# A change to a kernel

A Trainium2 kernel in raw Bass. Each change is traced through the code before it is run; then its result is given, and at the end why.

## The inputs

From the reference program:

~~~python
D_MODEL = 1024
BATCH = 1
SEQ = 512
DEPTH = 2
N_MEM = 256
NORM_EPS = 1e-6
NEG_INF = -1e30
ATTN_BLOCK = 128
LRU_WIDTH = 1024
LRU_BLOCKS = 16
LRU_BLOCK_DIM = LRU_WIDTH // LRU_BLOCKS
CONV_WIDTH = 4
LRU_C = 8.0
LRU_A_MIN = 0.9
LRU_A_MAX = 0.999
DIL_GROUPS = ((128, 1), (512, 4), (2048, 16))
DIL_HEADS = 4
DIL_HEAD_DIM = 128
DIL_WIDTH = DIL_HEADS * DIL_HEAD_DIM
DIL_QKV = len(DIL_GROUPS) * DIL_WIDTH
MEM_HEADS = 4
MEM_HEAD_DIM = 64
MEM_WIDTH = MEM_HEADS * MEM_HEAD_DIM
NSA_HEADS = 16
NSA_KV_GROUPS = 2
NSA_HEADS_PER_GROUP = NSA_HEADS // NSA_KV_GROUPS
NSA_HEAD_DIM = 64
NSA_WIDTH = NSA_HEADS * NSA_HEAD_DIM
NSA_KV = NSA_KV_GROUPS * NSA_HEAD_DIM
CMP_BLOCK = 32
CMP_STRIDE = 16
SLC_BLOCK = 64
SLC_TOP_N = 8
WIN_SIZE = 512
PHI_HIDDEN = 256
SEL_FORCE = 1e6
N_EVEN = (DEPTH + 1) // 2
N_ODD = DEPTH // 2
HAWK_IN_SPLITS = (LRU_WIDTH, LRU_WIDTH, DIL_QKV, DIL_QKV, DIL_QKV, DIL_WIDTH, MEM_WIDTH, MEM_WIDTH)
HAWK_IN = sum(HAWK_IN_SPLITS)
MEM_LEN = 256
def setup_inputs(seed=0):
    out = dict(first_inputs(seed))
    for name, value in second_inputs(seed + 1).items():
        if name != "x":
            out[name + "_2"] = value
    return out
def setup_inputs(seed=0):
    import zlib
    import numpy as np
    out = dict(_drawn_inputs(seed))
    spreads = {}
    factors = {'hawk_norm': 5.693,
     'hawk_gate_a_b': 8.0,
     'hawk_gate_x_b': 8.0,
     'hawk_mem_norm': 8.0,
     'nsa_norm': 7.273,
     'nsa_pe_k': 8.0,
     'nsa_pe_v': 2.949,
     'nsa_mem_norm': 8.0,
     'mem_2': 3.609,
     'lambda_q1_2': 4.649,
     'lambda_k1_2': 4.924,
     'lambda_q2_2': 8.0,
     'lambda_k2_2': 6.804,
     'diff_subln_g_2': 38.924,
     'w_mem_kv_2': 3.529,
     'w_br_mem_2': 3.528,
     'router_bias_2': 6.895}
    for name, (base, spread) in spreads.items():
        noise = np.random.default_rng([zlib.crc32(name.encode()), seed]).standard_normal(out[name].shape)
        drawn = base * np.exp(spread * noise) if base else spread * noise
        out[name] = __import__('jax').numpy.asarray(drawn.astype(out[name].dtype))
    for name, factor in factors.items():
        out[name] = (out[name] * factor).astype(out[name].dtype)
    return out
~~~

## The kernel

This version passes the check below. Parts that the changes do not touch are left out, as marked.

~~~python
import itertools
from collections import namedtuple
from contextlib import ExitStack, contextmanager
import concourse.bass as bass
import numpy as np
from concourse import mybir
F32 = mybir.dt.float32
F32R = mybir.dt.float32r
I32 = mybir.dt.int32
ALU = mybir.AluOpType
ACT = mybir.ActivationFunctionType
AX_X = mybir.AxisListType.X
P = 128
BANK = 512
SEQ = 512
TT = SEQ // P
D = 1024
# ... lines 18 to 24 left out
DIL_GROUPS, DIL_HEADS, DIL_HD = 3, 4, 128
# ... lines 26 to 29 left out
NSA_HEADS, NSA_GROUPS, NSA_HD = 16, 2, 64
CMP_BLOCK, CMP_STRIDE = 32, 16
N_CMP = (SEQ - CMP_BLOCK) // CMP_STRIDE + 1
# ... lines 33 to 40 left out
MAX_BLOCKS = N_EXPERTS + MAX_OVER
# ... lines 42 to 52 left out
    ps = ident = columns = w_slots = col = fetched = n_fetched = early = n_early = expert_fetched = router_loaded = None
# ... lines 54 to 88 left out
def as_r(ap):
    t = ap.tensor
    if t.name not in rounded_views:
        nc, offset = places[t.name]
        rounded_views[t.name] = nc.alloc_sbuf_tensor_at(f"{t.name}_r", list(t.shape), F32R, offset=offset)
    return bass.AP(rounded_views[t.name], ap.offset, ap.ap)
# ... lines 95 to 99 left out
    pe.matmul(out, as_r(left[1]), as_r(right[0]), start=start, stop=False)
    pe.matmul(out, as_r(left[0]), as_r(right[1]), start=False, stop=False)
    return pe.matmul(out, as_r(left[0]), as_r(right[0]), start=False, stop=stop)
def idle_products(pe, m, n, bank=7):
    for _ in range(n):
        pe.matmul(m.ps[:, bank * BANK:bank * BANK + P], m.ident[:, :], m.ident[:, :], start=True, stop=True)
def split(dve, hi, lo, rounded, at, done):
    dve.tensor_copy(as_r(hi), lo).then_inc(rounded, 1)
    dve.wait_ge(rounded, at)
    dve.tensor_tensor(as_r(lo), lo, as_r(hi).bitcast(F32), ALU.subtract).then_inc(done, 1)
# ... lines 110 to 116 left out
def start_first(sp, m, loads):
    for i, (dst, src) in enumerate(loads):
        sp.dma_start(dst, src).then_inc(m.early[i], 16)
    m.n_early += 1
def take_first(sp, m, loaded):
    for i in range(2):
        sp.wait_ge(m.early[i], 16 * m.n_early)
# ... lines 124 to 131 left out
def projection(nc, m, xT, jobs, ahead=False, early=False, beside=None, angles=None, rider=None):
    ps = m.ps
# ... lines 134 to 163 left out
        bank = (4 * (n % 2) + j) * BANK
        kind, col, w, first_col, toks_of = job["kind"], j * P, job["width"], 0, [j]
# ... lines 166 to 184 left out
    with stage(nc, "weights_loaded*4", "rounded", "weights_split*2", "first_loaded*2", "first_rounded", "first_split", "pair_read", "tile_ready", "tile_taken",
# ... lines 186 to 219 left out
        def _(dve):
# ... lines 221 to 244 left out
            def low_of_turned(raw, hi, scale, c, j, turn):
                dve.wait_ge(s.hi_taken, turn + j + 1)
                dve.scalar_tensor_tensor(out=as_r(raw[:, 4 * c + j, :]), in0=angles.turned[:, (turn + j) % 2, :], scalar=scale,
                                         in1=as_r(hi[:, 4 * c + j, :]).bitcast(F32), op0=ALU.mult, op1=ALU.subtract).then_inc(s.lo_taken, 1)
            def low_of_first():
                hi, lo = weight_part(m, 0)
                w = plan[0].job["width"]
                for k in range(4):
                    dve.wait_ge(s.first_rounded, k + 1)
                    dve.tensor_tensor(as_r(lo[:, k, 0:w]), lo[:, k, 0:w], as_r(hi[:, k, 0:w]).bitcast(F32),
                                      ALU.subtract).then_inc(s.first_split, 1)
# ... lines 256 to 324 left out
        def _(act):
# ... lines 326 to 332 left out
            for k in range(4):
# ... lines 334 to 336 left out
                act.activation(as_r(hi[:, k, 0:w]), lo[:, k, 0:w], ACT.Copy).then_inc(s.first_rounded, 1)
# ... lines 338 to 421 left out
def output_product(nc, m, yT, w, x, rescale=1.0, rider=None, norm=None):
# ... lines 423 to 426 left out
    with Tensors(nc) as sb, stage(nc, "weights_loaded*2", "first_loaded*2", "rounded", "y_rounded", "y_split", "first_rounded", "first_split",
                                  "weights_split", "read", "before_loaded", "before_scaled", "turned", "taken", *rider.names, *(NORM_SIGNALS if norm else ())) as (block, s):
        t_ = norm_tensors(sb) if norm else None
        before = t_.scratch[:, TT - 1, :] if norm else None
# ... lines 431 to 510 left out
        def _(act):
            w_hi, w_lo = weight_part(m, 0)
            for k in range(K):
                if k < steps[0][2]:
                    act.wait_ge(s.first_loaded[k // 2], 16)
                    act.activation(as_r(w_hi[:, k, :]), w_lo[:, k, :], ACT.Copy).then_inc(s.first_rounded, 1)
                act.activation(as_r(hi[:, k, :]), yT[k], ACT.Copy).then_inc(s.y_rounded, 1)
            if rider.act:
                rider.act(act, s)
            if norm:
                open_root(act, s, t_)
                if norm.before is not None:
                    act.wait_ge(s.before_loaded, 16)
                    act.activation(before, before, ACT.Copy, scale=rescale).then_inc(s.before_scaled, 1)
                else:
                    for t in range(TT):
                        act.activation(x[:, t, :], x[:, t, :], ACT.Copy, scale=rescale).then_inc(s.rescaled, 1)
                def take_columns(t):
                    for half in range(2):
                        act.wait_ge(s.turned, 2 * t + half + 1)
                        act.activation(norm.columns[:, 4 * half:4 * half + 4, t * P:(t + 1) * P], turned_half(t, half), ACT.Copy).then_inc(s.taken, 1)
# ... lines 532 to 539 left out
        def _(dve):
# ... lines 541 to 562 left out
            for q, (n, k0, ks) in enumerate(steps):
                w_hi, w_lo = weight_part(m, q % 2)
                for k in range(k0, k0 + ks) if n == 0 else ():
                    if q == 0:
                        dve.wait_ge(s.first_rounded, k + 1)
                        dve.tensor_tensor(as_r(w_lo[:, k, :]), w_lo[:, k, :], as_r(w_hi[:, k, :]).bitcast(F32), ALU.subtract).then_inc(s.first_split, 1)
                    dve.wait_ge(s.y_rounded, k + 1)
                    dve.tensor_tensor(as_r(yT[k]), yT[k], as_r(hi[:, k, :]).bitcast(F32), ALU.subtract).then_inc(s.y_split, 1)
# ... lines 571 to 590 left out
    return bag(pieces=running(len(u["pieces"]) for u in units),
               chunks=running(len(u["chunks"]) for u in units),
               dve_copies=running(sum(c["by"] == "dve" for c in u["chunks"]) for u in units),
               act_copies=running(sum(c["by"] == "act" for c in u["chunks"]) for u in units),
               products=running(u.get("products") is not None for u in units),
               closed=running(u["closes"] for u in units),
               scaled=running(len(u["pieces"]) if u["scales"] else 0 for u in units),
               mixed=running(len(u["pieces"]) if u["mixes"] else 0 for u in units))
def piece(mms, at, n, col, stat=0, parts=1, ready=None):
    return bag(mms=mms, at=at, n=n, col=col, stat=stat, parts=parts, ready=ready)
# ... lines 601 to 607 stand in the diff
    outs = [k for k, u in enumerate(units) if u.get("finish")]
    room = [flat(w[:, :, :]) for w in m.w_slots]
    width = 1280
    n_tables = tables["n"] if tables else 0
    quads = tables.get("build_quad") if tables else None
# ... lines 613 to 625 stand in the diff
        def e(k, p):
            return e_of[k % n_buf][:, p.col:p.col + p.n]
        def score_ap(p):
            return ps[:, p.at:p.at + p.n]
        def key_place(k, c):
            u = units[k]
            if u["kind"] == "cmp":
                return cmp_keys[:, u["quad"] % 2, :]
            return by_key[k % n_keys][:, c["dst"]:c["dst"] + c["n"]]
        def keys_left(k):
            old = k - n_keys
            if old < 0:
                return 0
            return cnt.products[old + (1 if units[old].get("products") is not None or not units[old]["chunks"] else 2)]
        def part(p, ap, i):
            size = p.n // p.parts
            return ap[:, i * size:(i + 1) * size]
# ... lines 643 to 648 stand in the diff
            elif units[old]["chunks"]:
                eng.wait_ge(s.turned, cnt.chunks[old + 1])
            else:
                eng.wait_ge(s.turned, cnt.chunks[old + 2])
# ... lines 653 to 656 left out
        def _(sp):
            for dst, src in loads:
                sp.dma_start(dst, src).then_inc(s.table_loaded, 16)
            for rows in zero_rows:
                sp.dma_start(rows.rearrange("(b p) d -> p b d", p=P),
                             zeros[:, :].unsqueeze(1).broadcast_to([P, MAX_BLOCKS, D])).then_inc(s.cleared, 16)
            if zero_rows:
                sp.wait_ge(s.cleared, 16 * len(zero_rows))
            if early:
                for place in (1, 2):
                    wait_left(sp, max(k for k in range(n_units) if k % n_buf == place))
                start_first(sp, m, early)
        @block.tensor
        def _(pe):
            def scores(k):
# ... lines 672 to 677 stand in the diff
                            mm = pe.matmul(out, left, right, start=i == 0, stop=i == len(mms) - 1)
                    mm.then_inc(s.scores_ready, 1)
            def turn(k):
                u = units[k]
# ... lines 682 to 692 left out
                for c in u["chunks"]:
                    for col, at in c["turns"]:
                        mm = pe.transpose(ps[:, at:at + P], held[:, col:col + P], m.ident[:, :])
                    mm.then_inc(s.turned, 1)
            def product(k):
# ... lines 698 to 708 left out
                if u.get("paired"):
                    products = u["products"](by_key[(k - 1) % n_keys], by_key[k % n_keys], cmp_keys)
                else:
                    products = [(slice(0, P), *p) for p in u["products"](by_key[k % n_keys], cmp_keys)]
                for n, (to, left, right, col, n_cols) in enumerate(products):
# ... lines 714 to 722 stand in the diff
                    turn(k - lag)
                if 0 <= k - lag - 1:
                    product(k - lag - 1)
        @block.vector
        def _(dve):
# ... lines 728 to 733 left out
            def scan(k):
# ... lines 735 to 738 left out
                if u["kind"] == "cmp":
                    dve.wait_ge(s.scores_ready, cnt.pieces[k + 1])
                    dve.wait_ge(s.quad_tabled, u["quad"] + 1)
# ... lines 742 to 746 left out
                elif u["kind"] == "table":
                    if u.get("head") is not None:
                        dve.wait_ge(s.tabled, u["head"] + 1)
                    for n, p in enumerate(u["pieces"]):
                        dve.wait_ge(s.scores_ready, cnt.pieces[k] + p.ready)
                        dve.tensor_tensor_reduce(e(k, p), score_ap(p), u["tables"][n], -1.0, 3.0e38, ALU.add, ALU.min,
                                                 nt[:, p.stat:p.stat + 1]).then_inc(s.scanned, 1)
                else:
                    for n, p in enumerate(u["pieces"]):
                        dve.wait_ge(s.scores_ready, cnt.pieces[k] + n + 1)
                        dve.tensor_reduce(nt[:, p.stat:p.stat + p.parts], score_ap(p).rearrange("p (a n) -> p a n", a=p.parts), AX_X,
                                          ALU.max, negate=True).then_inc(s.scanned, 1)
                if mode == "joined" and u["closes"]:
# ... lines 760 to 762 left out
                    dve.tensor_tensor(spread[:, :, :], low_top[:, :].unsqueeze(1).broadcast_to([P, 3, TT]), tops,
                                      ALU.subtract).then_inc(s.spread_found, 1)
# ... lines 765 to 785 left out
                        link(dve.tensor_reduce(tot, e(k, u["pieces"][0]).rearrange("p (a n) -> p a n", n=32), AX_X, ALU.add))
# ... lines 787 to 821 left out
        def _(act):
            def exponent(k):
# ... lines 824 to 827 left out
                for n, p in enumerate(u["pieces"]):
                    act.wait_ge(s.scanned, cnt.pieces[k] + n + 1)
                    if u["kind"] == "cmp":
# ... lines 831 to 845 left out
            def copy(k):
                for n, c in enumerate(units[k]["chunks"]):
                    if c["by"] == "act":
                        act.wait_ge(s.turned, cnt.chunks[k] + n + 1)
                        if keys_left(k):
                            act.wait_ge(s.multiplied, keys_left(k))
                        act.activation(key_place(k, c), ps[:, c["at"]:c["at"] + c["n"]], ACT.Copy).then_inc(s.copied_act, 1)
            def finish(k):
# ... lines 854 to 859 stand in the diff
                if 0 <= k - lag < n_units:
                    copy(k - lag)
                if 0 <= k - lag - 1:
                    finish(k - lag - 1)
        @block.gpsimd
        def _(pool):
            def build(head):
                if head >= tables.get("n_rows", 2):
                    pool.wait_ge(s.scanned, tables["free"](head, cnt))
                tables["build"](pool, head).then_inc(s.tabled, 1)
            def build_quad(q):
                if q >= 2:
                    pool.wait_ge(s.scanned, tables["free_quad"](q, cnt))
                quads(pool, q).then_inc(s.quad_tabled, 1)
            def scale(k):
                u = units[k]
                w = wt[:, k % n_slots, :]
                for n, p in enumerate(u["pieces"]):
                    if u["kind"] == "cmp":
# ... lines 879 to 885 left out
            if loads:
                pool.wait_ge(s.table_loaded, 16 * len(loads))
# ... lines 888 to 922 left out
def stacked_scores(out, q, k):
    return [(out, [(as_r(q), as_r(k[:, 0, :])), (as_r(q), as_r(k[:, 1, :]))])]
def memory_columns(nc, m, heads, hd, score_mms, value_of, finish, early):
    per = P // hd
    units = []
# ... lines 928 to 956 left out
    units = []
# ... lines 958 to 971 left out
def memory_heads_64(nc, m, qms, kms, vm, yT, first, early):
    column_attention(nc, m, memory_pairs(m, qms, kms, vm, gated_by(yT, first), lambda h: 1024 * (h % 2), 2048), 2, 2, 3, 3, "alone",
                     early=early, n_keys=3)
def lru_rider(sb, m, a, xa, yT, steps):
# ... lines 976 to 983 left out
    def sync(sp, s):
        sp.wait_ge(s.zeroed, 2)
# ... lines 986 to 1036 left out
        return dict(kind="G", chunks=1, width=BANK, parts=range(4), ready=ready, product=product, before=before, take=take)
# ... lines 1038 to 1067 left out
    def pool(eng, s):
        for blk in blocks:
            eng.memset(blk[:, :, :], 0.0).then_inc(s.zeroed, 1)
# ... lines 1071 to 1088 left out
        def job(name, chunks, width, kind, take, skip=0):
# ... lines 1090 to 1137 left out
def normed_columns(nc, m, x, gain, xT, mem, mem_gain, memT, rows, pieces, blank=(), start=None):
    mem_rows, mem_normed = [flat(w[:, 0:4, :]).rearrange("p (t d) -> p t d", t=MT) for w in m.w_slots]
    with Tensors(nc) as sb, stage(nc, "x_loaded*4", "mem_loaded", "zeroed", "vectors_loaded", "vectors_turned", "columned", "opened",
# ... lines 1141 to 1150 left out
        def _(sp):
            if start:
                sp.dma_start(m.ident[:, :], start["ident"]).then_inc(s.vectors_loaded, 16)
# ... lines 1154 to 1156 left out
            if start:
                sp.wait_ge(s.zeroed, 1)
# ... lines 1159 to 1165 left out
        def _(pe):
            if start:
                pe.wait_ge(s.vectors_loaded, 16 * (len(placed) + 1))
                for g in range(2):
                    pe.transpose(m.ps[:, 7 * BANK + g * P:7 * BANK + (g + 1) * P], vectors[:, g, :], m.ident[:, :]).then_inc(s.vectors_turned, 1)
# ... lines 1171 to 1189 left out
        def _(act):
# ... lines 1191 to 1205 left out
            for k in range(2 * DK):
                if k == 2:
                    act.wait_ge(s.inverted, 2)
                    for t in range(MT):
                        act.activation(mem_normed[:, t, :], mem_rows[:, t, :], ACT.Copy, scale=inv[:, TT + t:TT + t + 1]).then_inc(s.mem_scaled, 1)
                act.wait_ge(s.turned, k + 1)
                to, g, n = (xT, gain, SEQ) if k < DK else (memT, mem_gain, N_MEM)
                act.activation(as_r(to.hi[:, k % DK, :]), bank(k, n), ACT.Copy, scale=g[:, k % DK:k % DK + 1]).then_inc(s.taken, 1)
        @block.vector
        def _(dve):
            dve.memset(opened[:, :], 1.0).then_inc(s.opened, 1)
            if start:
                dve.memset(vectors[:, :, :], 0.0).then_inc(s.zeroed, 1)
# ... lines 1219 to 1233 left out
            for k in range(2 * DK):
                dve.wait_ge(s.taken, k + 1)
                to, g, n = (xT, gain, SEQ) if k < DK else (memT, mem_gain, N_MEM)
                dve.scalar_tensor_tensor(out=as_r(to.lo[:, k % DK, :]), in0=bank(k, n), scalar=g[:, k % DK:k % DK + 1],
                                         in1=as_r(to.hi[:, k % DK, :]).bitcast(F32), op0=ALU.mult, op1=ALU.subtract).then_inc(s.split, 1)
# ... lines 1239 to 1252 left out
def dilated(nc, m, a, qT, kT, v, yT, spare, early):
    slopes = alibi_slopes(DIL_GROUPS * DIL_HEADS)
    with Tensors(nc) as sb:
# ... lines 1256 to 1264 left out
        units = []
# ... lines 1266 to 1286 left out
        tables = dict(n=DIL_HEADS, build=build, free=lambda h, cnt: cnt.pieces[DIL_GROUPS * (h - 1)])
        column_attention(nc, m, units, 1, 4, 5, 6, "joined", tables, idle=(8, 3, 3), early=early,
                         loads=[(dist[:, at[g]:at[g + 1]], a[name]) for g, name in enumerate(("dist_near", "dist_by4", "dist_by16"))])
# ... lines 1290 to 1299 left out
def compress(nc, m, a, kc, vc, k_cmp, v_cmp, gates, tables):
# ... lines 1301 to 1304 left out
    with Tensors(nc) as sb, stage(nc, "w1_loaded*8", "w2_loaded", "tables_loaded", "zeroed", "embedded", "sums_ready", "sums_taken", "turned",
# ... lines 1306 to 1309 left out
        off = sb("offset", [P, 4])
# ... lines 1311 to 1314 left out
        def _(sp):
# ... lines 1316 to 1319 left out
            sp.dma_start(tables.causal[:, :], a["dist_causal"]).then_inc(s.tables_loaded, 16)
            sp.dma_start(tables.cmp_tab[:, :, :], a["dist_cmp"]).then_inc(s.tables_loaded, 16)
# ... lines 1322 to 1328 left out
        def _(pe):
            def turn(i):
                pe.wait_ge(s.sums_taken, i + 1)
                for h in range(2):
                    n = 2 * i + h
                    pe.transpose(m.ps[:, (4 + n) * BANK:(4 + n) * BANK + rows], sums[0:rows, i, h * P:(h + 1) * P],
                                 m.ident[0:rows, 0:rows]).then_inc(s.turned, 1)
# ... lines 1336 to 1352 left out
            for g in range(NSA_GROUPS):
                for h in range(2):
                    mm = pe.matmul(m.ps[0:N_CMP, BANK + g * NSA_HD:BANK + (g + 1) * NSA_HD],
                                   hid[:, 2 + h, g * N_CMP:(g + 1) * N_CMP], w2[1][:, h, :], start=h == 0, stop=h == 1)
# ... lines 1357 to 1359 left out
        def _(pool):
            pool.memset(tables.zeros[:, :], 0.0)
        @block.vector
        def _(dve):
            for t in src:
                dve.memset(t[:, :, SEQ:], 0.0).then_inc(s.zeroed, 1)
# ... lines 1366 to 1372 stand in the diff
            dve.tensor_scalar(g, g, sees_any[:, 0:1], None, ALU.mult)
            for n in range(4):
                dve.wait_ge(s.turned, n + 1)
                at = (4 + n) * BANK + n_col - 1
                dve.tensor_copy(off[:, n:n + 1], m.ps[:, at:at + 1]).then_inc(s.offset, 1)
# ... lines 1378 to 1386 stand in the diff
                                    m.ps[0:N_CMP, BANK + g * NSA_HD:BANK + (g + 1) * NSA_HD]).then_inc(s.offset, 1)
            dve.wait_ge(s.offset, 9)
        @block.scalar
        def _(act):
            for i in range(2):
                act.wait_ge(s.sums_ready, i + 1)
                act.activation(sums[0:rows, i, :], m.ps[0:rows, (2 + i) * BANK:(2 + i) * BANK + PHI], ACT.Copy).then_inc(s.sums_taken, 1)
            for n in range(4):
                act.wait_ge(s.offset, n + 1)
                blocks = m.ps[:, (4 + n) * BANK:(4 + n) * BANK + NSA_GROUPS * per_group].rearrange("p (g n) -> p g n", n=per_group)
                act.activation(hid[:, n, :].rearrange("p (g n) -> p g n", n=N_CMP), blocks[:, :, 0:N_CMP], ACT.Silu,
                               bias=off[:, n:n + 1]).then_inc(s.hidden, 1)
            act.wait_ge(s.offset, 9)
            for g in range(NSA_GROUPS):
                for i in range(2, 4):
                    act.activation(v_cmp[32 * i:32 * i + N_CMP, g, i // 2, 64 * (i % 2):64 * (i % 2) + 64],
                                   m.ps[0:N_CMP, BANK + g * NSA_HD:BANK + (g + 1) * NSA_HD], ACT.Copy)
def stack_halves(dst, per, scale=1.0):
    def hi(act, bank, c, j):
        for h in range(2):
            n = 2 * (per * c + j) + h
            ins = act.activation(as_r(dst[0:64, n, :]), bank[64 * h:64 * h + 64, :], ACT.Copy, scale=scale)
        return ins
    def low(dve, bank, c, j):
        for h in range(2):
            n = 2 * (per * c + j) + h
            ins = dve.scalar_tensor_tensor(out=as_r(dst[64:128, n, :]), in0=bank[64 * h:64 * h + 64, :], scalar=scale,
                                           in1=as_r(dst[0:64, n, :]).bitcast(F32), op0=ALU.mult, op1=ALU.subtract)
        return ins
    return bag(hi=hi, low=low)
def twice_halves(dst, per=1):
    def hi(act, bank, c, j):
        for h in range(2):
            n = 2 * (per * c + j) + h
            for to in range(2):
                ins = act.activation(as_r(dst[64 * to:64 * to + 64, n, 0, :]), bank[64 * h:64 * h + 64, :], ACT.Copy)
# ... lines 1423 to 1441 left out
def nsa_layer(nc, m, a, x, moe):
# ... lines 1443 to 1445 left out
    with Tensors(nc) as sb:
        yT = sb("nsa_yT", [P, NSA_OUT // P, SEQ])
        with Tensors(nc) as sb1:
            qs = sb1("q_stack", [P, NSA_HEADS, SEQ])
            kc, vc = (sb1(n, [P, NSA_GROUPS, SEQ + CMP_BLOCK]) for n in ("kc", "vc"))
            ks, kw = (sb1(n, [P, NSA_GROUPS, 2, SEQ]) for n in ("ks", "kw"))
            vs, vw = (sb1(n, [P, TT, NSA_GROUPS, 192]) for n in ("vs", "vw"))
            gates = sb1("gates", [P, TT, 3 * NSA_HEADS])
            qms, kms, vm = memory_rooms(m)
            with Tensors(nc) as sb2:
# ... lines 1456 to 1458 left out
                normed_columns(nc, m, x, m.col["nsa_norm"], xT, a["mem"][0], m.col["nsa_mem_norm"], memT, rows_in(qs),
                               job_pieces(keys), [vs, vw, vm])
                mem_k, mem_v, mem_q = memory_jobs(qms, kms, vm, a["nsa_w_mem_kv"][0], memT, job("qm", 1, 256, "T", None))
                ks_, kw_, qs_ = twice_halves(ks), twice_halves(kw), stack_halves(qs, 4, NSA_HD ** -0.5)
                projection(nc, m, xT, [
                    dict(keys, take=take_part([take_halves(kc, 1), take_halves(vc, 1), no_index(ks_.hi), no_index(kw_.hi)]),
                         parts=[("T", i * P, P) for i in range(4)], low=[None, None, indexed(ks_.low), indexed(kw_.low)]),
                    dict(job("vs", 1, 2 * P + 3 * NSA_HEADS, "N", take_values(vs, vw, gates)),
                         spans=[(0, NSA_COLS["vs"], P), (P, NSA_COLS["vw"], P + 3 * NSA_HEADS)]),
                    mem_k,
                    dict(job("q", 2, 512, "T", qs_.hi), low=qs_.low),
                    mem_v,
                    job("z", 2, 512, "T", take_T(yT, ACT.Silu)),
# ... lines 1472 to 1478 stand in the diff
            nsa_attention(nc, m, a, qs, ks, kw, k_cmp, vs, vw, v_cmp, gates, yT, moe, tables,
                          memory_pairs(m, qms, kms, vm, gated_by(yT, 8), lambda h: 0, 1536),
                          first_loads(m, a["nsa_w_out"][0], pieces_of(NSA_OUT // P)[0][1]))
        with Tensors(nc) as sb1:
            output_product(nc, m, [yT[:, k, :] for k in range(NSA_OUT // P)], a["nsa_w_out"][0], x, rider=tables_rider(sb1, m, a))
def alibi_slopes(n):
    return [float(v) for v in np.exp2(-8.0 * np.arange(1, n + 1) / n).astype(np.float32)]
def nsa_attention(nc, m, a, qs, ks, kw, k_cmp, vs, vw, v_cmp, gates, yT, moe, tables, memory, early):
    causal, cmp_tab, zeros = tables
    with Tensors(nc) as sb:
        rows = sb("table_rows", [P, 4, SEQ])
        quads = sb("table_quads", [P, 2, TT, 4, 32])
        units, unit_of = [], {}
        for q in range(NSA_HEADS // 4):
            g = q // 2
# ... lines 1494 to 1502 stand in the diff
                    def products(even_keys, odd_keys, cmp_keys, h0=h0, b=b, v_=v_, g=g, q=q):
                        cmp = [] if b else [(slice(0, P), v_cmp[:, g, (h0 % 4) // 2, :], cmp_keys[:, q % 2, :], 0, SEQ)]
                        sides = [[(slice(64 * i, 64 * i + 64), *p) for p in causal_products(keys, lambda j: v_[:, j, g, 64:128])]
                                 for i, keys in enumerate((even_keys, odd_keys))]
                        return cmp + [p for both in zip(*sides) for p in both]
                    for h in (h0, h0 + 1):
# ... lines 1509 to 1511 left out
                        units.append(unit(
                            "table", head=h, opens=b == 0, gate=gates[:, :, 3 * h + b + 1],
                            tables=causal_tables(rows[:, h % 4, :]),
                            pieces=causal_pieces(m, lambda out, t, h=h, k_=k_: stacked_scores(out, qs[:, h, t * P:(t + 1) * P],
# ... lines 1516 to 1518 left out
        slopes = alibi_slopes(NSA_HEADS)
        def build(pool, head):
            return pool.tensor_scalar(rows[:, head % 4, :], causal[:, :], -slopes[head], 1.0, ALU.mult, ALU.mult)
        def build_quad(pool, q):
            for n in range(4):
                ins = pool.tensor_scalar(quads[:, q % 2, :, n, :], cmp_tab[:, :, :], -slopes[4 * q + n], 1.0, ALU.mult, ALU.mult)
# ... lines 1525 to 1531 stand in the diff
    c2 = float(np.float32(np.round((2 * np.pi - c1) * 2 ** 21) / 2 ** 21))
    c3 = float(np.float32(2 * np.pi - c1 - c2))
    memT, minus_lam = m.late.memT, m.late.minus_lam
    cos, sin = m.late.angles[:, 0, :], m.late.angles[:, 1, :]
# ... lines 1536 to 1554 left out
    def turn(ks):
        def run(pe, s):
            pe.wait_ge(s.mem_loaded, 16)
            for k in ks:
                if k >= 4:
                    pe.wait_ge(s.mem_split, k - 3)
                for t in range(MT):
                    mm = pe.transpose(m.ps[:, bank_of(k) + t * P:bank_of(k) + (t + 1) * P], rows[:, t, k * P:(k + 1) * P], m.ident[:, :])
# ... lines 1563 to 1566 left out
    def mem_low(ks):
        def run(dve, s):
            for k in ks:
                dve.wait_ge(s.mem_taken, k + 1)
                dve.tensor_tensor(as_r(memT.lo[:, k, :]), m.ps[:, bank_of(k):bank_of(k) + N_MEM], as_r(memT.hi[:, k, :]).bitcast(F32),
                                  ALU.subtract).then_inc(s.mem_split, 1)
        return run
    def act(eng, s):
        for k in range(DK):
            eng.wait_ge(s.mem_turned, k + 1)
            eng.activation(as_r(memT.hi[:, k, :]), m.ps[:, bank_of(k):bank_of(k) + N_MEM], ACT.Copy).then_inc(s.mem_taken, 1)
# ... lines 1578 to 1626 left out
def diff_attention(nc, m, a, q, k, v, minus_lam, mask, early):
# ... lines 1628 to 1635 left out
    units = []
    for h in range(DA_HEADS):
# ... lines 1638 to 1640 left out
        units.append(unit("table", causal_pieces(m, score_mms(h, 1)), causal_chunks(1536, "act", "act", "act"), mixes=True,
                          tables=causal_tables(mask), products=lambda keys, cmp_keys, value=value: causal_products(keys, value),
# ... lines 1643 to 1666 left out
def merge_branches(nc, m, xT, w_gates, branches, norm, mergedT, early):
    steps = [(n, b) for n in range(2) for b in range(3)]
    pieces = []
# ... lines 1670 to 1674 left out
    with Tensors(nc) as sb, stage(nc, "weights_loaded*2", "first_loaded*2", "early_rounded", "first_split", "rounded", "y_split",
# ... lines 1676 to 1762 left out
        def _(act):
            def round_early(hi, lo):
                for k in range(4):
                    act.activation(as_r(hi[:, k, :]), lo[:, k, :], ACT.Copy).then_inc(s.early_rounded, 1)
            hi, lo = weight_part(m, 0)
            for k in (0, 2):
                act.wait_ge(s.first_loaded[k // 2], 16)
                for i in (k, k + 1):
                    act.activation(as_r(hi[:, i, :]), lo[:, i, :], ACT.Copy).then_inc(s.early_rounded, 1)
# ... lines 1772 to 1775 left out
            act.activation(as_r(chooser[:, :, :]), m.ident[0:DA_HEADS, 0:DA_HEADS].unsqueeze(2).broadcast_to([DA_HEADS, DA_HEADS, P]),
                           ACT.Copy).then_inc(s.chooser_ready, 1)
# ... lines 1778 to 1787 left out
        def _(dve):
# ... lines 1789 to 1799 left out
            def scale_heads(heads):
# ... lines 1801 to 1805 left out
                dve.wait_ge(s.normed, heads[-1] + 1)
# ... lines 1807 to 1856 left out
def round_piece(act, hi, raw, done):
    act.activation(as_r(flat(hi)), flat(raw), ACT.Copy).then_inc(done, 1)
def split_piece(dve, hi, raw, done):
    dve.tensor_tensor(as_r(flat(raw)), flat(raw), as_r(flat(hi)).bitcast(F32), ALU.subtract).then_inc(done, 1)
def route(block, s, sb, m, c, x, moe, hi, raw, fetched, first_rows, xe, picked_bank, turn_first, tail):
# ... lines 1862 to 1870 left out
    picked, place, earlier = (sb(n, [P, TT, N_EXPERTS]) for n in ("picked", "place", "earlier"))
# ... lines 1872 to 1904 left out
    def _(act):
        act.activation(lgT[:, :], logit_bank, ACT.Copy).then_inc(s.logits_out, 1)
# ... lines 1907 to 1911 left out
        for half in range(2):
            act.wait_ge(s.rows_picked, half + 1)
            act.activation(xe[:, half * 512:(half + 1) * 512], m.ps[:, (picked_bank + half) * BANK:(picked_bank + half + 1) * BANK],
                           ACT.Copy).then_inc(s.rows_taken, 1)
# ... lines 1916 to 1923 left out
    def _(dve):
# ... lines 1925 to 1947 left out
        dve.tensor_tensor(lg[:, :, :], lg[:, :, :], spread(best[:, :], N_EXPERTS), ALU.subtract).then_inc(s.centred, 1)
# ... lines 1949 to 1993 left out
        dve.tensor_copy(moe.slot[:, :], flat(slot[:, :, :])).then_inc(s.placed, 1)
        link(dve.tensor_scalar(cnt[:, 0:1], end[:, N_EXPERTS - 1:N_EXPERTS], 1.0, None, ALU.add))
        dve.tensor_copy(moe.n_late[:, :], cnt[:, 0:1]).then_inc(s.tabled, 1)
# ... lines 1997 to 2004 left out
        dve.tensor_tensor(moe.late_row[:, 0:MAX_OVER], beyond, c.number[:, 1:1 + MAX_OVER], ALU.add).then_inc(s.tabled, 1)
        dve.memset(moe.late_expert[:, MAX_OVER:], 1).then_inc(s.tabled, 1)
        dve.memset(moe.late_row[:, MAX_OVER:], SECOND_BLOCK).then_inc(s.tabled, 1)
# ... lines 2008 to 2030 left out
    after = {}
# ... lines 2032 to 2053 left out
def route_and_run_experts(nc, m, a, layer, kept, x, router, moe, raw, hi):
    F = D_FF // P
    order, room, after, uses = ring_plan()
# ... lines 2057 to 2061 left out
    with Tensors(nc) as sb, stage(nc, *names, f"loaded*{RAW_ROOMS}", *(f"first_{n}" for n in names), "first_loaded*6", "first_y_left", "x_scaled", "tail_made", "tail_turned", "tail_taken", "gathered*8", "joined", *ROUTE_SIGNALS) as (block, s):
# ... lines 2063 to 2091 left out
        def _(sp):
# ... lines 2093 to 2103 left out
            with sp.Fori(0, late) as i:
# ... lines 2105 to 2107 left out
                sp.dma_start(xe[:, :], rows_at(moe.x_rows, row)).then_inc(s.first_x_loaded, 16)
# ... lines 2109 to 2112 left out
            sp.dma_start(xe[:, :], rows_at(moe.x_rows, MAX_OVER + 2)).then_inc(s.x_loaded, 16)
# ... lines 2114 to 2116 left out
            for job in order:
                b, p = job
                if job in after:
                    if p == DOWN[0] and b + 1 < N_EXPERTS:
                        sp.wait_ge(s.x_turned, 2 * (b - 1))
                        sp.dma_start(xe[:, :], rows_at(moe.x_rows, MAX_OVER + b + 1)).then_inc(s.x_loaded, 16)
# ... lines 2123 to 2215 left out
        def _(act):
            def round_x(x, turned, at_, done):
                for half in range(2):
                    act.wait_ge(turned, at_ + (half + 1))
                    act.activation(as_r(flat(x.hi[:, 4 * half:4 * half + 4, :])), bank(x_bank + half), ACT.Copy).then_inc(done, 1)
            def silu(done):
                act.activation(sg[:, :], bank(gate_bank), ACT.Silu).then_inc(done, 1)
            def round_h(done):
                act.activation(as_r(flat(hT.hi[:, :, :])), bank(turn_bank), ACT.Copy).then_inc(done, 1)
            def take_out(done, to=ye[:, :]):
                for n in range(2):
                    act.activation(to[:, n * 512:(n + 1) * 512], bank(out_bank + n), ACT.Copy).then_inc(done, 1)
# ... lines 2228 to 2278 left out
            for b in range(1, N_EXPERTS):
# ... lines 2280 to 2286 left out
                else:
                    for n, at_bank in enumerate((7, x_bank)):
                        act.wait_ge(s.tail_turned, n + 1)
                        act.activation(kept.by_row[:, n, :], bank(at_bank), ACT.Copy).then_inc(s.tail_taken, 1)
# ... lines 2291 to 2304 left out
        def _(dve):
            def split_x(x, rounded, at_, done):
                for half in range(2):
                    dve.wait_ge(rounded, at_ + (half + 1))
                    rows = slice(4 * half, 4 * half + 4)
                    dve.tensor_tensor(as_r(flat(x.lo[:, rows, :])), bank(x_bank + half), as_r(flat(x.hi[:, rows, :])).bitcast(F32),
                                      ALU.subtract).then_inc(done, 1)
            def hidden(done):
                dve.tensor_tensor(h[:, :], sg[:, :], bank(up_bank), ALU.mult).then_inc(done, 1)
            def split_h(done):
                dve.tensor_tensor(as_r(flat(hT.lo[:, :, :])), bank(turn_bank), as_r(flat(hT.hi[:, :, :])).bitcast(F32),
                                  ALU.subtract).then_inc(done, 1)
# ... lines 2317 to 2379 left out
        def _(pool):
            late = n_late(pool)
            with pool.Fori(0, late) as i:
                pool.wait_ge(s.first_out_taken, 2 * i + 4)
                pool.dma_start(rows_at(moe.y_rows, i), ye[:, :]).then_inc(s.first_y_stored, 16)
# ... lines 2385 to 2389 left out
            for b in range(1, KEPT):
                pool.wait_ge(s.out_taken, 2 * b)
                pool.dma_start(rows_at(moe.y_rows, MAX_OVER + b), ye[:, :]).then_inc(s.y_stored, 16)
            pool.wait_ge(s.y_stored, 16 * (KEPT - 1))
            for t in range(TT):
# ... lines 2395 to 2398 left out
                for i in range(2):
                    n = i * TT + t
                    pool.indirect_dma_start(out=gathered[2 * t + i], out_offset=None, in_=moe.y_rows,
                                            in_offset=bass.IndirectOffsetOnAxis(ap=moe.slot[:, n:n + 1], axis=0)).then_inc(s.gathered[2 * t + i], 16)
# ... lines 2403 to 2411 left out
def high_columns(act, s, m, xT, t):
    for half in range(2):
        act.wait_ge(s.turned, 2 * t + half + 1)
        act.activation(as_r(xT.hi[:, 4 * half:4 * half + 4, t * P:(t + 1) * P]), turned_bank(m, t, half), ACT.Copy).then_inc(s.taken, 1)
# ... lines 2416 to 2426 left out
        mm = pe.matmul(m.ps[:, (2 * t + half) * BANK:(2 * t + half + 1) * BANK], kept.by_row[:, n, t * P:(t + 1) * P],
                       kept.rows[n][:, half * 512:(half + 1) * 512], start=n == 0, stop=n == len(kept.rows) - 1)
    return mm
def combine_and_norm(nc, m, x, kept, norm, xT, pieces, out):
    with Tensors(nc) as sb, stage(nc, "spread", "shift_loaded", "shift_rounded", "shift_split", "turned", "taken", "stored", "scaled", *NORM_SIGNALS) as (block, s):
# ... lines 2432 to 2483 left out
        def _(act):
            def scale(t):
                act.wait_ge(s.centred, t + 1)
                act.wait_ge(s.step, 4 * t + 4)
                act.activation(x[:, t, :], t_.scratch[:, t, :], ACT.Copy, scale=t_.inv[:, t:t + 1]).then_inc(s.scaled, 1)
# ... lines 2489 to 2499 left out
        def _(dve):
# ... lines 2501 to 2508 left out
            if xT:
                dve.tensor_copy(as_r(picks[:, :, :]), m.ident[0:DK, 0:DK].unsqueeze(2).broadcast_to([DK, DK, P])).then_inc(s.shift_split, 1)
# ... lines 2511 to 2513 left out
                dve.tensor_tensor(as_r(shift_lo[:, :]), shift[:, :], as_r(shift_hi[:, :]).bitcast(F32), ALU.subtract).then_inc(s.shift_split, 1)
# ... lines 2515 to 2668 left out
def program(nc, a, out):
    with Tensors(nc) as sb, nc.psum_tensor("ps", [P, 8 * BANK], F32) as ps:
        m = Chip()
        m.ps, m.col = ps, {}
        m.router_loaded = nc.alloc_semaphore("router_loaded")
        m.expert_fetched = nc.alloc_semaphore("expert_fetched")
        m.early, m.n_early = [nc.alloc_semaphore(f"first_half_{i}") for i in range(2)], 0
        m.fetched, m.n_fetched = nc.alloc_semaphore("pieces_fetched"), 0
        m.ident = sb("ident", [P, P])
# ... lines 2678 to 2682 left out
        moe = bag(
            x_rows=nc.dram_tensor("expert_x_rows", (MAX_BLOCKS * P, D), F32, kind="Internal").ap(),
            y_rows=nc.dram_tensor("expert_y_rows", (MAX_BLOCKS * P, D), F32, kind="Internal").ap(),
# ... lines 2686 to 2693 left out
def kernel(**inputs):
# ... lines 2695 to 2704 left out
    result = run_bass_kernel_spmd(nc, [arrays], core_ids=[0])
    return result.results[0]["out"]
~~~

## The check

Each version is built for the chip and then run in the instruction-level simulator with its race detector on. The run must end, and the outputs must be finite and agree with the reference within bounds. A version can fail by a data race, a semaphore race, a deadlock, NaN or inf, wrong values, a read of memory that it has not written, or a refusal by the build. The simulator fills memory that was never written with NaN and refuses most reads of bytes that still belong to an earlier tile.

## Change 1, to the kernel above

~~~diff
--- before.py
+++ after.py
@@ -601,7 +601,7 @@
 def unit(kind, pieces, chunks, closes=True, scales=True, mixes=False, **more):
     return dict(more, kind=kind, pieces=pieces, chunks=chunks, closes=closes, scales=scales, mixes=mixes)
 def column_attention(nc, m, units, n_sets, lag, n_buf, n_slots, mode, tables=None, finish_by="dve", minus_lam=None,
-                     zero_rows=(), zeros=None, loads=(), idle=(), early=(), n_keys=2):
+                     zero_rows=(), zeros=None, loads=(), idle=(), early=(), n_keys=2, cmp_scores=None):
     ps = m.ps
     n_units = len(units)
     cnt = unit_counts(units)
@@ -613,13 +613,14 @@
     last_pass = n_units + lag + 1
     with Tensors(nc) as sb, stage(nc, "scores_ready", "scanned", "spread_found", "exp_done", "factors_done", "weighed", "scaled",
                                   "mixed", "turned", "copied_dve", "copied_act", "multiplied", "out_taken", "step", "tabled",
-                                  "quad_tabled", "cleared", "table_loaded") as (block, s):
+                                  "quad_tabled", "cleared", "table_loaded", "cmp_made", "cmp_copied") as (block, s):
         places_ = [room[b // 3][:, (b % 3) * width:(b % 3 + 1) * width] for b in range(min(6, n_buf + n_keys))]
         for _ in range(n_buf + n_keys - 6):
             places_.append(sb("more_scores", [P, width])[:, :])
         e_of, by_key = places_[:n_buf], places_[n_buf:]
         ntop, total, wt = (sb(x, [P, n_slots, 16 if quads else TT]) for x in ("minus_top", "total", "weight"))
         cmp_keys = sb("cmp_by_key", [P, 2, SEQ]) if quads else None
+        cmp_rows = sb("cmp_rows", [P, len(cmp_scores), SEQ]) if cmp_scores else None
         if mode == "joined":
             low_top, norm = sb("lowest", [P, TT]), sb("norm", [P, TT])
             spread, factor = sb("spread", [P, 3, TT]), sb("factor", [P, 3, TT])
@@ -643,6 +644,8 @@
         def group_slots(tensor, k, n):
             first = (k - n + 1) % n_slots
             return tensor[:, first:first + n, :]
+        def cmp_bank(q):
+            return 4 + q
         def wait_left(eng, old):
             if units[old]["mixes"]:
                 eng.wait_ge(s.mixed, cnt.mixed[old + 1])
@@ -672,6 +675,13 @@
                 if k >= n_sets:
                     ready = s.scanned if units[k - n_sets]["kind"] != "plain" else s.exp_done
                     pe.wait_ge(ready, cnt.pieces[k - n_sets + 1])
+                if units[k]["kind"] == "cmp":
+                    q = units[k]["quad"]
+                    pe.wait_ge(s.cmp_copied, q + 1)
+                    for t in range(TT):
+                        mm = pe.transpose(ps[:, t * P:(t + 1) * P], cmp_rows[:, q, t * P:(t + 1) * P], m.ident[:, :])
+                    mm.then_inc(s.scores_ready, 1)
+                    return
                 for p in units[k]["pieces"]:
                     for out, mms in p.mms:
                         for i, (left, right) in enumerate(mms):
@@ -714,9 +724,15 @@
                     mm = pe.matmul(ps[to, out + col:out + col + n_cols], left, right, start=u["first"] and n < u.get("starts", 1),
                                    stop=bool(u.get("finish")) and n >= len(products) - (2 if u.get("paired") else 1))
                 mm.then_inc(s.multiplied, 1)
+            for q, heads in enumerate(cmp_scores or ()):
+                for i, (left, right) in enumerate(heads):
+                    mm = pe.matmul(ps[32 * i:32 * i + 32, cmp_bank(q) * BANK:(cmp_bank(q) + 1) * BANK], left, right, start=True, stop=True)
+                mm.then_inc(s.cmp_made, 1)
             for k in range(last_pass):
                 if k < n_units:
                     scores(k)
+                if k == 0 and cmp_scores:
+                    pe.wait_ge(s.cmp_copied, len(cmp_scores))
                 if k < len(idle):
                     idle_products(pe, m, idle[k])
                 if 0 <= k - lag < n_units:
@@ -854,6 +870,9 @@
                 if units[k].get("finish") and finish_by == "act":
                     act.wait_ge(s.multiplied, cnt.products[k + 1])
                     units[k]["finish"](act, ps[:, units[k]["out"] * BANK:(units[k]["out"] + 1) * BANK]).then_inc(s.out_taken, 1)
+            for q in range(len(cmp_scores or ())):
+                act.wait_ge(s.cmp_made, q + 1)
+                act.activation(cmp_rows[:, q, :], ps[:, cmp_bank(q) * BANK:(cmp_bank(q) + 1) * BANK], ACT.Copy).then_inc(s.cmp_copied, 1)
             for k in range(last_pass):
                 if k < n_units:
                     exponent(k)
@@ -1366,7 +1385,7 @@
             dve.wait_ge(s.zeroed, 2)
             for t, name in zip(src, "kv"):
                 dve.tensor_copy(t[:, 0, SEQ::2], m.col[f"nsa_pe_{name}"][:, 0:n_pos]).then_inc(s.embedded, 1)
-            dve.memset(as_r(k_cmp[:, :, :, :]).bitcast(F32), 0.0).then_inc(s.zeroed, 1)
+            dve.memset(k_cmp[:, :, :], 0.0).then_inc(s.zeroed, 1)
             dve.memset(v_cmp[:, :, :, :], 0.0).then_inc(s.zeroed, 1)
             dve.wait_ge(s.tables_loaded, 48)
             g = gates[:, 0, 0:3 * NSA_HEADS:3]
@@ -1378,9 +1397,8 @@
             dve.wait_ge(s.zeroed, 4)
             dve.wait_ge(s.result_ready, 2)
             result = m.ps[:, 0:N].rearrange("p (g n) -> p g n", n=N_CMP)
-            dve.tensor_copy(as_r(k_cmp[:, :, 0, 0:N_CMP]), result).then_inc(s.offset, 1)
+            dve.tensor_copy(k_cmp[:, :, 0:N_CMP], result).then_inc(s.offset, 1)
             dve.wait_ge(s.offset, 5)
-            dve.tensor_tensor(as_r(k_cmp[:, :, 1, 0:N_CMP]), result, as_r(k_cmp[:, :, 0, 0:N_CMP]).bitcast(F32), ALU.subtract)
             for g in range(NSA_GROUPS):
                 for i in range(2):
                     dve.tensor_copy(v_cmp[32 * i:32 * i + N_CMP, g, i // 2, 64 * (i % 2):64 * (i % 2) + 64],
@@ -1472,7 +1490,7 @@
                     mem_q,
                     job("zm", 1, 256, "T", take_T(yT, ACT.Silu, first=8, per=2)),
                 ], ahead=True)
-            k_cmp = sb1("k_cmp", [P, NSA_GROUPS, 2, 32])
+            k_cmp = sb1("k_cmp", [P, NSA_GROUPS, 32])
             v_cmp = sb1("v_cmp", [P, NSA_GROUPS, 2, P])
             tables = bag(causal=sb1("causal", [P, SEQ]), cmp_tab=sb1("cmp_tab", [P, TT, 32]), zeros=sb1("zeros", [P, D]))
             compress(nc, m, a, kc, vc, k_cmp, v_cmp, gates, tables)
@@ -1494,9 +1512,7 @@
             unit_of["cmp", q] = len(units)
             units.append(unit(
                 "cmp", quad=q, gate=gates[:, :, 12 * q:12 * q + 12:3], table=quads[:, q % 2, :, :, :].rearrange("p t h n -> p (t h n)"),
-                pieces=[piece([x for t in range(TT) for i in range(4)
-                               for x in stacked_scores(m.ps[:, t * P + i * 32:t * P + (i + 1) * 32], qs[:, 4 * q + i, t * P:(t + 1) * P],
-                                                       k_cmp[:, g, :, :])], 0, SEQ, 0)],
+                pieces=[piece(None, 0, SEQ, 0)],
                 chunks=[dict(by="dve", at=1536, n=512, dst=0, turns=[(t * P, 1536 + t * P) for t in range(TT)])]))
             for h0 in (4 * q, 4 * q + 2):
                 for b, (k_, v_) in enumerate(((ks, vs), (kw, vw))):
@@ -1525,7 +1541,8 @@
             return ins
         tables = dict(n=NSA_HEADS, build=build, build_quad=build_quad, n_rows=4, free=lambda head, cnt: cnt.pieces[unit_of[head - 4, 1] + 1],
                       free_quad=lambda q, cnt: cnt.pieces[unit_of["cmp", q - 2] + 1])
-        column_attention(nc, m, units, 1, 3, 4, 4, "alone", tables, zero_rows=(moe.x_rows, moe.y_rows), zeros=zeros, idle=(6, 4, 4, 2), early=early, n_keys=4)
+        column_attention(nc, m, units, 1, 3, 4, 4, "alone", tables, zero_rows=(moe.x_rows, moe.y_rows), zeros=zeros, idle=(6, 4, 4, 2), early=early, n_keys=4,
+                         cmp_scores=[[(k_cmp[:, q // 2, :], as_r(qs[:, 4 * q + i, :]).bitcast(F32)) for i in range(4)] for q in range(NSA_HEADS // 4)])
 def tables_rider(sb, m, a):
     magic = 1.5 * 2.0 ** 23
     c1 = 6.28125
~~~

### Trace

1. The hunks, in order.
   - `column_attention` gains `cmp_scores=None`.
   - Its stage gains semaphores `cmp_made` and `cmp_copied`. `cmp_rows` is `[P, 4, 512]` F32 in SBUF.
   - `cmp_bank(q)` is bank 4 + q.
   - `scores(k)` for a "cmp" unit waits, makes four transposes from `cmp_rows` into bank 0, increments `scores_ready` once, returns.
   - The PE prologue writes banks 4 to 7. A wait for `cmp_copied` >= 4 follows `scores(0)`.
   - The ACT prologue copies banks 4 to 7 into `cmp_rows`.
   - `compress`: `k_cmp` becomes a plain F32 memset and a plain copy, and the low-part subtraction goes.
   - `k_cmp` shrinks to `[P, 2, 32]`.
   - The "cmp" piece has `mms` None.
   - The NSA call passes four lists of four (left, right) pairs.

2. Prologue shapes. For q=0, i=0, left is `k_cmp[:, 0, :]` = [128, 32], right is `qs[:, 0, :]` = [128, 512], out is `ps[0:32, 2048:2560]`, one whole bank. For q=3, i=3, left is group 1, right is head 15, out is `ps[96:128, 3584:4096]`, the end of bank 7. The output start partitions 0, 32, 64 and 96 are the column tiles that the Trainium skill's "TensorE: Matmul & The Clock Gate" allows. Both operands are F32 in SBUF: `as_r(...).bitcast(F32)` undoes the float32r type, and `k_cmp` is plain. Contraction covers 128 partitions on each side, and 512 output columns fit one bank.

3. Do four `start=True` matmuls in one bank clear each other? The Trainium skill's "PSUM — Partial Sum Buffer" confines the clear to the 32-partition quadrants written, and clears bits only. Each of the four writes its own quadrant, and none accumulates afterwards. Data in all 128 partitions survives.

4. Is the product the old number? `stack_halves` writes the high part of q to partitions 0:64 and the low part to 64:128 of `qs`. The old pair of products gave (q_hi + q_lo)·(k_hi + k_lo), with `k_cmp` over all 128 partitions. The new `tensor_copy` takes `m.ps[:, 0:N]`, the same 128 partitions, N = 62, viewed [P, 2, 31], into `k_cmp[:, :, 0:31]`. One full-precision product gives q_hi·k + q_lo·k. Scale and group (`q // 2`) agree with the old `g`. The value stands.

5. Layout after the turn. `cmp_rows[32*i + n, q, token]` holds head i, block n. The transpose for t puts tokens t*128.. on partitions and 32*i + n on columns t*128 + 32*i + n of bank 0. The removed code wrote `t * P + i * 32`, the same place. Each transpose has [128, 128] F32 input, with `m.ident` as the existing turns use. Column n = 31 comes from the zeroed `k_cmp` column, hence 0, finite as before.

6. Compress initialization: `dve.memset(k_cmp[:, :, :], 0.0)` is still the third increment of `zeroed` and `v_cmp` the fourth, before `wait_ge(s.zeroed, 4)`. The copy is `offset` 5. The removed `tensor_tensor` had no increment, and the four `v_cmp` copies still take `offset` to 9. The `offset` 5 wait remains. No remaining line in the diff reads a second index of `k_cmp`, or its rounded view. The first reader, the PE prologue, sits in a later stage. The body of `stage` is left out; `qs`, `ks` and the old `k_cmp` already cross that boundary from DVE or ACT to PE, with no semaphore shared between stages for them.

7. Handshake by hand. PE issues q=0: four matmuls, the last increments `cmp_made` to 1; ACT waits for 1, reads bank 4, writes `cmp_rows[:, 0, :]`, `cmp_copied` = 1. Meanwhile PE writes bank 5, so banks differ. Up to q=3: `cmp_made` = 4, ACT reads bank 7, `cmp_copied` = 4. Does one increment cover four matmuls? The Trainium skill's tensor page says matmuls start and complete in program order, so it does. Each semaphore has one incrementing engine, so no foreign increment can meet a wait.

8. First loop trip: `scores(0)` is the cmp unit of quad 0, `unit_of["cmp", 0]` = 0. It waits for `cmp_copied` >= 1 and turns into bank 0, which the prologue never touched. Then PE waits for 4. `idle_products` on bank 7 comes after that wait, so ACT's read of bank 7 is finished. Products with a later `out` bank among 4 to 7 come only at k - lag - 1 >= 0, k = 4 with lag 3, also later. No overwrite or bank meeting.

9. A middle trip: the cmp unit of quad 1 sits at k = 9 if each quad has one cmp and eight table units. It waits `scanned` for unit 8, frees bank 0, waits `cmp_copied` >= 2 (already 4), makes four transposes, one increment. `len(pieces)` is 1, so `cnt.pieces` rises by 1, matching the DVE wait `cnt.pieces[k + 1]`. The last cmp unit, quad 3 at k = 27, waits for 4 and indexes `cmp_rows[:, 3, ...]`, within 4.

10. Could a cycle form? ACT's prologue waits only on PE's prologue, and PE's prologue waits on nothing from ACT. The PE waits for `cmp_copied` need only those four copies, which precede `exponent(0)` on ACT. DVE and Pool are not in it. Bank 4 to 7 users of the previous stage ended at the stage boundary. No cycle.

11. `piece(None, ...)`: the only printed consumer of `p.mms` is the loop after the new `return`. `part`, `e` and `score_ap` use `at`, `n`, `col`, all unchanged. Other callers leave `cmp_scores` None: `cmp_scores or ()` and the conditional allocation skip everything.

12. Space: 8 KiB is added. Attention phase inside `nsa_layer`: `yT` 20 (10 chunks), `qs` 32, `kc`/`vc` 8.5, `ks`/`kw` 16, `vs`/`vw` 12, gates 0.75, `k_cmp` 0.25, `v_cmp` 2, causal 2, cmp_tab 0.5, zeros 4, rows 8, quads 4, two `more_scores` 10, `cmp_keys` 4, `cmp_rows` 8, statistics 0.75: about 133 KiB. The projection phase holds the first six, 89.25 KiB, plus `xT` high and low at 32 and `memT` high and low at 16, if those are in `sb2`: about 137 KiB. Their allocation is left out, but on this shape the new phase stays below a peak that already fits.

13. Weighing. The riskiest new access is the reuse of banks 4 to 7, by idle products in bank 7 among others, after ACT reads them; `pe.wait_ge(s.cmp_copied, len(cmp_scores))` at k == 0 closes it. Quadrant clears, layout, group index, counts and initialization all agree. What remains open is left-out allocation and a builder rule for F32 at a 96-partition output. The forecast is a pass.

Verdict before the run: it passes the check (chance of passing: 84 in 100).

### Result

The version passed the check. It also gave the right result on a Trainium2 chip.

## Why change 1 passed

A near version failed with a data race:

~~~text
PsumBankConflict: PSUM bank conflict (core 0): Activation READ(ps) and the earlier PE WRITE(ps) both use PSUM bank 7, partitions 0-31, and nothing orders them: the earlier instruction is PE instruction #3164 and engine Activation is only synchronized with PE instructions through #3154.
Prior Instruction I-6016 :  PE Matmult out=[dt.float32@ps_set+3584:[[4096, 128], [1, 128]]] in=[dt.float32@ident_0_set:[[128, 128], [1, 128]], dt.float32@ident_0_set:[[128, 128], [1, 128]]] start_tensor_calc=True stop_tensor_calc=True tile_size=(128, 128) tile_position=(0, 0) 
[cut]
~~~

From that version to this one:

~~~diff
--- before.py
+++ after.py
@@ -683,6 +683,4 @@
                     mm.then_inc(s.scores_ready, 1)
                     return
-                if k == 1 and cmp_scores:
-                    pe.wait_ge(s.cmp_copied, len(cmp_scores))
                 for p in units[k]["pieces"]:
                     for out, mms in p.mms:
@@ -734,4 +732,6 @@
                 if k < n_units:
                     scores(k)
+                if k == 0 and cmp_scores:
+                    pe.wait_ge(s.cmp_copied, len(cmp_scores))
                 if k < len(idle):
                     idle_products(pe, m, idle[k])
~~~

The place most likely to break is bank 7. The last prologue product, q=3, goes to `cmp_bank(3)`, which is bank 7, and ACT copies that bank into `cmp_rows[:, 3, :]`. `idle_products` also writes bank 7 by default, and `idle=(6, 4, 4, 2)` asks for six such products on trip 0. `scores(0)` waits only for `cmp_copied` >= 1, which frees bank 4 alone. The line `if k == 0 and cmp_scores: pe.wait_ge(s.cmp_copied, len(cmp_scores))` stands before `idle_products` and holds PE until all four copies are done.

The near version had the same wait inside `scores`, at k == 1, so the idle products of trip 0 ran before it. Its message names a PE Matmult of `ident` by `ident` at `ps_set+3584`, 128 columns: an idle product in bank 7. The Activation READ of that bank is, likely, the q=3 copy. ACT is ordered with PE only through #3154, likely the last prologue matmul, while the idle product is #3164.

The deciding rule is that two engines may not use one bank and quadrant unordered. The message reports it, and the Trainium skill's PSUM page states it for the hardware.

The trace in hindsight. The forecast was right. Step 8 decided it: bank 7 is the idle bank, and the wait for 4 precedes `idle_products`. Step 13 ranks that access first. A recount of step 12 gives 132.75 KiB for the attention phase and 137.25 KiB for projection; that comparison rested on left-out allocations, as the step says. Step 9 rested on unseen unit order in part, and steps 6 and 10 on the left-out body of `stage`. The result settles the doubts left in step 13: the build accepted the space and the F32 products whose output starts at partition 96, and the chip gave the right result.

To carry over. When a new prologue borrows PSUM banks that another engine drains, find the first later write to each bank, filler products on a default bank included, and check that the wait for that bank's drain stands before it in PE's order, not one loop trip later.
